# A change to a kernel

A Trainium2 kernel in raw Bass. Each change is traced through the code before it is run; then its result is given, and at the end why.

## The inputs

From the reference program:

~~~python
D_MODEL = 1024
BATCH = 1
SEQ = 256
DEPTH = 2
N_MIXERS = 2
N_HEADS = 8
HEAD_DIM = D_MODEL // N_HEADS
ATTN_WIDTH = N_HEADS * HEAD_DIM
BLOCK = 256
TOPK_BLOCKS = 3
QUERY_CHUNK = 32
CONV_WIDTH = 3
D_FF = int(math.ceil((8 * D_MODEL / 3) / 256) * 256)
N_ATTN_LAYERS = (DEPTH + 1) // 2
N_CONV_LAYERS = DEPTH // 2
EPS = 1e-6
N_A_LAYERS = DEPTH // 2
N_B_LAYERS = DEPTH - N_A_LAYERS
MIX_W = D_MODEL
MEM_LEN = 256
MEM_HEADS = 4
MEM_HEAD_DIM = 64
MEM_W = MEM_HEADS * MEM_HEAD_DIM
SEQ_MIX_W = MIX_W - MEM_W
HGRN_EXPAND = 128
HGRN_HEADS = SEQ_MIX_W // HGRN_EXPAND
HGRN_DK = HGRN_EXPAND
HGRN_DV = SEQ_MIX_W // HGRN_HEADS
HGRN_CHUNK = 64
SB_HEAD_DIM = 64
SB_HEADS = SEQ_MIX_W // SB_HEAD_DIM
SB_BLOCK = 128
A_IN_W = 4 * SEQ_MIX_W + MEM_W
B_IN_W = SEQ_MIX_W + MEM_W
N_GROUPS = 4
EXPERTS_PER_GROUP = 4
N_EXPERTS = N_GROUPS * EXPERTS_PER_GROUP
TOP_K_IN_GROUP = 2
D_EXPERT = 256
DEEPNORM_ALPHA = (2 * DEPTH) ** 0.25
DEEPNORM_BETA = (8 * DEPTH) ** -0.25
def setup_inputs(seed=0):
    out = dict(first_inputs(seed))
    for name, value in second_inputs(seed + 1).items():
        if name != "x":
            out[name + "_2"] = value
    return out
def setup_inputs(seed=0):
    import zlib
    import numpy as np
    out = dict(_drawn_inputs(seed))
    spreads = {}
    factors = {'norm_mix': 3.464,
     'norm_ffn': 4.515,
     'q_gain': 8.0,
     'k_gain': 8.0,
     'mem_2': 3.461,
     'a_gnorm_2': 8.0,
     'w_mem_kv_2': 2.999,
     'b_group_2': 8.0,
     'b_router_2': 8.0}
    for name, (base, spread) in spreads.items():
        noise = np.random.default_rng([zlib.crc32(name.encode()), seed]).standard_normal(out[name].shape)
        drawn = base * np.exp(spread * noise) if base else spread * noise
        out[name] = __import__('jax').numpy.asarray(drawn.astype(out[name].dtype))
    for name, factor in factors.items():
        out[name] = (out[name] * factor).astype(out[name].dtype)
    return out
~~~

## The kernel

This version passes the check below. Parts that the changes do not touch are left out, as marked.

~~~python
# ... lines 1 to 3 stand in the diff
F32 = mybir.dt.float32
F32R = mybir.dt.float32r
U8 = mybir.dt.uint8
I32 = mybir.dt.int32
ALU = mybir.AluOpType
ACT = mybir.ActivationFunctionType
AX = mybir.AxisListType
P = 128
S = 256
TT = S // P
D = 1024
KT = D // P
NC = 512
UK = 4
RAW = 6
SPL = 3
DEPTH = 2
HEADS = 8
FF = 2816
FW = 256
NFF = FF // FW
NEXP = 16
GRP = 4
NTILE = NEXP + GRP
MIX = 768
HG = MIX // P
# ... lines 30 to 33 left out
class Count:
    def __init__(self, sem):
        self.sem, self.n, self.per, self.it = sem, 0, 0, None
    def value(self, ahead=0):
        return self.n + ahead if self.it is None else self.it * self.per + (self.n + ahead)
    def up(self, by=1):
        self.n += by
        return self.value()
# ... lines 42 to 67 left out
PLAN = stream_plan()
# ... lines 69 to 71 left out
def build(nc, A, out):
    ctx = ExitStack()
    with ctx:
        def sb(name, shape, dt=F32):
            return ctx.enter_context(nc.sbuf_tensor(name, shape, dt))
        def sem(name):
            return ctx.enter_context(nc.semaphore(name))
        raw = [sb(f"raw{i}", [P, UK, NC]) for i in range(RAW)]
        wh = [sb(f"w_high{i}", [P, UK, NC], F32R) for i in range(SPL)]
        wl = [sb(f"w_low{i}", [P, UK, NC], F32R) for i in range(SPL)]
        xs = sb("x_rows", [P, TT, D])
# ... lines 83 to 88 stand in the diff
        ah = sb("act_high", [P, 2, S], F32R)
        al = sb("act_low", [P, 2, S], F32R)
        ident = sb("ident", [P, P])
# ... lines 92 to 94 left out
        mlev = sb("mask_levels", [P, 8, P], U8)
        cols = sb("cols", [P, NCOL])
# ... lines 97 to 103 stand in the diff
        rwr = sb("router_parts", [P, KT, 40], F32R)
# ... lines 105 to 109 left out
        sfx = W[:, 6 * 256:12 * 256].rearrange("p (h t) -> p h t", h=HG)
        qd = W[:, 12 * 256:18 * 256].rearrange("p (h t) -> p h t", h=HG)
        kd = W[:, 18 * 256:24 * 256].rearrange("p (h t) -> p h t", h=HG)
        scD = W[:, 24 * 256:30 * 256].rearrange("p (h t) -> p h t", h=HG)
        scX = W[:, 30 * 256:33 * 256].rearrange("p (h t) -> p h t", h=HG)
# ... lines 115 to 132 left out
        ps = ctx.enter_context(nc.psum_tensor("ps", [P, 8, 512], F32))
# ... lines 134 to 138 left out
        ada_first = [sem(f"ada_first{i}") for i in range(6)]
# ... lines 140 to 145 stand in the diff
        act_step = sem("act_step")
        dve_step = sem("dve_step")
# ... lines 148 to 151 left out
        mod_taken = sem("mod_taken")
# ... lines 153 to 157 left out
        xt_ready = sem("xt_ready")
        v_ready = sem("v_ready")
        hh_ready = sem("hh_ready")
        h_ready = sem("h_ready")
        lin_evac = sem("lin_evac")
# ... lines 163 to 166 left out
        x_ready = sem("x_ready")
        s_ready = sem("s_ready")
        nmax_ready = sem("nmax_ready")
        e_ready = sem("e_ready")
        p_ready = sem("p_ready")
        pt_ready = sem("pt_ready")
        pt_evac = sem("pt_evac")
        o_ready = sem("o_ready")
        oh_ready = sem("oh_ready")
        ol_ready = sem("ol_ready")
# ... lines 177 to 186 left out
        qk_in = sem("qk_in")
        dk_ready = sem("dk_ready")
        lev_scores = sem("lev_scores")
        lev_taken = sem("lev_taken")
        exp_ready = sem("exp_ready")
# ... lines 192 to 218 left out
        y_half = sem("y_half")
# ... lines 220 to 225 stand in the diff
        first_halves = [cring[:, 0, :, :], cring[:, 1, :, :],
# ... lines 227 to 239 left out
        def moba_wave(w):
            heads = []
            for h in (2 * w, 2 * w + 1):
                q, k, v = FT[:, h, :], FT[:, 8 + h, :], tv[:, :, h * P:(h + 1) * P]
                heads.append(dict(
# ... lines 245 to 251 stand in the diff
                r = slice(64 * a, 64 * a + 64)
                q, k = FT[r, 18 + w, :], mk[r, l, w, :]
                v = mv[:, l, :, 128 * w + 64 * a:128 * w + 64 * a + 64]
# ... lines 255 to 262 stand in the diff
        MOBA = [moba_wave(w) for w in range(HEADS // 2)]
        MEM = [[mem_wave(l, w) for w in range(2)] for l in range(2)]
# ... lines 265 to 274 stand in the diff
        def out_of(w, m, banks):
            return ps[:, banks["outs"] + w % 2, 0:S * m["nb"]].rearrange("p (b t) -> p b t", t=S)
# ... lines 277 to 301 left out
        def half_heads(u):
            return slice(3 * u, 3 * u + 3)
        def level_bank(l, u):
            return 4 + 2 * u
        @block.sync
        def _(sp):
# ... lines 308 to 334 left out
            def columns(w, c0, width):
                v = w.rearrange("(k p) n -> p k n", p=P)
                for k in (0, UK):
                    load(v[:, k:k + 2, c0:c0 + width], v[:, k + 2:k + 4, c0:c0 + width],
                         lambda r: r[:, 0:2, 0:width], lambda r: r[:, 2:4, 0:width])
                    n[0] += 1
# ... lines 341 to 346 left out
            def gate_up(wg, wu, c0, j):
                g, u = (w.rearrange("(k p) n -> p k n", p=P) for w in (wg, wu))
                for q, k in enumerate((0, UK)):
                    load(g[:, k:k + UK, c0], u[:, k:k + UK, c0],
                         lambda r: r[:, :, 0:FW], lambda r: r[:, :, FW:2 * FW], j + q)
            def down(wd, c0, j):
                d = wd[c0, :].rearrange("(k p) (h n) -> p k h n", p=P, h=2)
                load(d[:, 0, :, :], d[:, 1, :, :], lambda r: r[:, 0:2, :], lambda r: r[:, 2:4, :], j)
# ... lines 355 to 418 left out
            for c in range(2):
                columns(A["w_out"][0], c * NC, NC)
# ... lines 421 to 432 stand in the diff
            for c0, w in ((0, 512), (512, 256), (768, 512), (1280, 256)):
# ... lines 434 to 446 left out
        def _(pool):
# ... lines 448 to 450 left out
                def chunk(c):
                    for q in range(2):
                        pool.wait_ge(ada_used, used.up())
                        pool.dma_start(cring[:, q, :, :], v[:, q * UK:(q + 1) * UK, bass.ds(c * NC, NC)]) \
                            .then_inc(ada_loaded[q], 16)
# ... lines 456 to 469 left out
# ... lines 470 to 475 stand in the diff
# ... lines 476 to 480 left out
            def router_rows(layer):
# ... lines 482 to 485 left out
                pool.dma_start(rbias[:, 0:4], A["b_group_2"][layer:layer + 1, :].to_broadcast([P, 4])) \
# ... lines 487 to 493 stand in the diff
            for dst, src in ((mstrict, "k_strict"), (nstrict, "k_nstrict"), (nones, "k_nones")):
                pool.dma_start(dst, A[src]).then_inc(row_loaded, 16)
# ... lines 496 to 502 stand in the diff
                for t in range(TT):
                    pool.tensor_tensor(xs[:, t, :], xs[:, t, :], lnv[:, 0, :], ALU.mult).then_inc(pool_step, 1)
                    pool.wait_ge(pool_step, pst.up())
                    pool.tensor_tensor(xs[:, t, :], xs[:, t, :], lnv[:, 1, :], ALU.add).then_inc(ln_applied if t else pool_step, 1)
# ... lines 507 to 516 left out
        def _(act):
# ... lines 518 to 533 left out
            def ahead(upto):
                while n[0] < upto + SPL:
                    split()
                    n[0] += 1
# ... lines 538 to 585 left out
            def transposed():
                for g in range(4):
                    act.wait_ge(xt_ready, xt.up())
                    act.activation(hh[:, 2 * g:2 * g + 2, :], bank_k(g), ACT.Copy).then_inc(hh_ready, 1)
                    hhr.up()
# ... lines 591 to 603 left out
            def chunk_ready(ph, c):
                ahead(PLAN[ph] + 2 * c + 1)
                act.wait_ge(unit_used, PLAN[ph] + 2 * c + 2)
# ... lines 607 to 619 left out
            def head_out(src, dst):
                act.wait_ge(o_ready, orr.up())
                act.activation(dst, src, ACT.Copy).then_inc(oh_ready, 1)
                act.wait_ge(oh_ready, ohr.up())
# ... lines 624 to 683 left out
# ... lines 684 to 690 stand in the diff
                    silr.up()
                def high():
                    act.wait_ge(at_ready, atr.up())
                    act.activation(ah[:, :, :], ps[:, 2, :].rearrange("p (k t) -> p k t", k=2), ACT.Copy).then_inc(ah_ready, 1)
                    ahr.up()
                def chunk(j):
                    high()
                    split(j)
                    silu()
                    split(j + 1, True)
                    split(j + 2)
# ... lines 702 to 704 left out
# ... lines 705 to 716 stand in the diff
            ffn("ffn0", NFF)
# ... lines 718 to 734 left out
            for g in range(2):
                act.activation(hh[:, 4 * g:4 * g + 4, :], Z[:, 1024 * g:1024 * g + 1024].rearrange("p (k t) -> p k t", k=4), ACT.Copy).then_inc(hh_ready, 1)
# ... lines 737 to 747 stand in the diff
                act.activation(mv[:, l, :, :].rearrange("p b m -> p (b m)"), pair(1, 2).rearrange("p a b -> p (a b)"), ACT.Copy).then_inc(lin_evac, 1)
# ... lines 749 to 755 stand in the diff
                act.wait_ge(lin_evac if last else act_step, (evac if last else step).up())
            def rows(c0, w):
# ... lines 758 to 824 stand in the diff
                act.wait_ge(row_loaded, rows_need)
                act.activation(rwh, rw, ACT.Copy).then_inc(rw_high, 1)
# ... lines 827 to 1020 left out
        def _(dve):
# ... lines 1022 to 1035 left out
            def ahead(upto):
                while n[0] < upto + SPL:
                    split()
                    n[0] += 1
            rtr, xrd, x0r = Count(root_ready), Count(x_ready), Count(x0_ready)
            xn, xt, v, hhr, hr = Count(xn_ready), Count(xt_ready), Count(v_ready), Count(hh_ready), Count(h_ready)
            accd, usedd = Count(ada_acc), Count(ada_used)
            rows_in = [0]
            dve.memset(st[:, 60:61], EPS).then_inc(dve_step, 1)
# ... lines 1045 to 1050 stand in the diff
                dve.memset(group_ids[:, GRP + g:GRP + g + 1], float(GRP * g)).then_inc(dve_step, 1)
                dve.wait_ge(dve_step, step.up())
            dve.wait_ge(cols_loaded, 16)
            dve.tensor_scalar(st[:, 62:63], cols[:, C_QG:C_QG + 1], P ** -0.5, None, ALU.mult).then_inc(dve_step, 1)
# ... lines 1055 to 1123 left out
            def transposed_plain():
                for g in range(4):
                    low(g)
                xt.n += 4
# ... lines 1128 to 1161 left out
            def maxima(waves, banks, w):
                dve.wait_ge(s_ready, sr.up())
                b, m = w % 2, waves[w]
                s = score_banks(w, banks)
                for t, (c0, c1) in enumerate(m["spans"]):
                    dve.tensor_reduce(
                        st[:, 8 + 4 * b + t:12 + 4 * b:2], s[:, :, c0:c1], AX.X, ALU.max, negate=True).then_inc(nmax_ready if t else dve_step, 1)
                    dve.wait_ge(nmax_ready if t else dve_step, (nmx if t else step).up())
# ... lines 1170 to 1246 left out
            mod_cols(0, 1, 3)
# ... lines 1248 to 1253 stand in the diff
                    for t in range(TT):
                        sil = Z[:, t * FW:(t + 1) * FW]
                        up = ps[:, t, FW:2 * FW]
                        dve.scalar_tensor_tensor(
                            Z[:, 512 + t * FW:512 + (t + 1) * FW], sil, weight(t, c), up, ALU.mult, ALU.mult).then_inc(act_ready, 1)
# ... lines 1259 to 1264 left out
                def chunk(c, j, between=None):
                    low_part()
                    if between:
                        between()
                    split(j)
                    split(j + 1)
                    product(c)
                    split(j + 2)
# ... lines 1273 to 1276 left out
                n[0] += 2
# ... lines 1278 to 1287 stand in the diff
                with looped(dve, loops - peeled, per) as it:
# ... lines 1289 to 1342 left out
            transposed_mod(*mod(1))
# ... lines 1344 to 1384 stand in the diff
            dve.wait_ge(scores_cleared, 1)
            ohr.up(2)
            def take(l, u):
                o, hs = level_bank(l, u), half_heads(u)
                if l == 0:
# ... lines 1390 to 1420 stand in the diff
# ... lines 1421 to 1424 left out
            def outs_scaled(a):
                dve.wait_ge(rs_ready, rsr.up())
                dve.tensor_tensor(two_heads(sfx, a), two_heads(pfx, a), two_heads(kd, a), ALU.mult).then_inc(v_ready, 1)
                dve.wait_ge(v_ready, v.up())
            def outs_low(a):
# ... lines 1430 to 1445 stand in the diff
# ... lines 1446 to 1498 left out
            def done():
                dve.wait_ge(dve_step, step.up())
# ... lines 1501 to 1694 left out
        def _(pe):
            lsp, used = Count(l_split), Count(unit_used)
            n = [0]
            def mm3(o, h1, l1, h2, l2, start, stop):
                pe.matmul(o, h1, h2, start=start, stop=False, skip_group_check=True)
                pe.matmul(o, h1, l2, start=False, stop=False, skip_group_check=True)
                return pe.matmul(o, l1, h2, start=False, stop=stop, skip_group_check=True)
            def unit_rows(u, bank, k0, w, first, last, rows0=False, fresh=()):
# ... lines 1703 to 1714 left out
                i.then_inc(unit_used, 1)
                used.up()
# ... lines 1717 to 1730 stand in the diff
            lin = [0]
            def chunk(kind, w=NC, fresh=False, between=None):
                if lin[0] >= 2:
                    pe.wait_ge(lin_evac, evac.up())
                pair = 2 * (lin[0] % 2)
# ... lines 1736 to 1755 left out
            def transposes(src):
                for g in range(4):
                    for k in range(2):
                        for t in range(TT):
                            c = (2 * g + k) * P
                            i = pe.transpose(ps[:, 4 + g, k * S + t * P:k * S + (t + 1) * P], src[:, t, c:c + P], ident[:, :])
                    i.then_inc(xt_ready, 1)
                    xt.up()
            usedd, msum, mtk = Count(ada_used), Count(mod_sums), Count(mod_taken)
            ft_acc = FT[:, :, :].rearrange("p (c a) t -> p c (a t)", a=2)
            def keep_busy(count, bank):
                for _ in range(count):
                    pe.matmul(ps[:, bank, 0:P], ones[:, :], ident[:, :], start=True, stop=True)
# ... lines 1769 to 1896 left out
# ... lines 1897 to 1903 stand in the diff
                        u = n[0] + j + q
                        for t in range(TT):
                            for k in range(UK):
                                bank_of_h(fresh and t == 0, k)
                                tok = slice(t * P, (t + 1) * P)
# ... lines 1909 to 1942 left out
                turn()
# ... lines 1944 to 1950 stand in the diff
                        gate_up(3 * r)
# ... lines 1952 to 1963 left out
            def ffn_gate(layer):
                pe.wait_ge(ada_used, usedd.up(4))
                mod_gate(layer, 1, 0)
# ... lines 1967 to 1982 left out
            pe.wait_ge(mod_taken, mtk.up(2))
# ... lines 1984 to 1986 left out
# ... lines 1987 to 2049 stand in the diff
                unit_features(n[0], 2, 2, UK * q, q == 0, q == 1)
                for t in range(TT):
                    for k in range(UK):
                        tok = slice(t * P, (t + 1) * P)
                        i = mm3(ps[:, 3, t * S:(t + 1) * S], hh[:, UK * q + k, tok], hl[:, UK * q + k, tok],
                                wh[n[0] % SPL][:, k, 256:512], wl[n[0] % SPL][:, k, 256:512],
                                q == 0 and k == 0 and t == 0, q == 1 and k == UK - 1)
# ... lines 2057 to 2066 stand in the diff
                q, b = divmod(r, blocks)
                if b == 0:
                    if q == 0:
                        pe.wait_ge(lin_evac, evac.up())
                    pe.wait_ge(l_split, lsp.up())
                u, cs = n[0] % SPL, slice(b * P, (b + 1) * P)
# ... lines 2073 to 2076 left out
                if b == blocks - 1:
                    j.then_inc(unit_used, 1)
                    used.up()
                    n[0] += 1
# ... lines 2081 to 2093 stand in the diff
                        h = 3 * u + j
                        if l < 8:
                            for t in range(TT):
                                tok = slice(t * P, (t + 1) * P)
                                c = (j % 2) * S + t * P
                                i = pe.matmul(ps[:, o + j // 2, c:c + P], kk[:, h, tok], (qd if l else q)[:, h, tok], start=True, stop=True)
                        else:
# ... lines 2101 to 2108 stand in the diff
            def head_squares(a):
                pe.wait_ge(exp_ready, exr.up())
                i = pe.matmul(ps[:, a, :], ones[:, :], two_heads(qd, a).rearrange("p a t -> p (a t)"), start=True, stop=True)
                i.then_inc(sq_sum, 1)
# ... lines 2113 to 2119 stand in the diff
                pe.matmul(o[:, P:S], v0, scX[:, h, :], start=True, stop=False, skip_group_check=True)
# ... lines 2121 to 2236 left out
                def turn():
                    pe.wait_ge(act_ready, acr.up())
                    for k in range(2):
                        i = pe.transpose(ps[:, 1, k * P:(k + 1) * P], Z[:, 512 + k * P:512 + (k + 1) * P], ident[:, :])
                    i.then_inc(at_ready, 1)
                    atr.up()
# ... lines 2243 to 2380 left out
    A = {name: nc.dram_tensor(f"in_{name}", a.shape, _mybir.dt.from_np(a.dtype), kind="ExternalInput").ap()
         for name, a in give.items()}
# ... lines 2383 to 2386 left out
~~~

## The check

Each version is built for the chip and then run in the instruction-level simulator with its race detector on. The run must end, and the outputs must be finite and agree with the reference within bounds. A version can fail by a data race, a semaphore race, a deadlock, NaN or inf, wrong values, a read of memory that it has not written, or a refusal by the build. The simulator fills memory that was never written with NaN and refuses most reads of bytes that still belong to an earlier tile.

## Change 1, to the kernel above

~~~diff
--- before.py
+++ after.py
@@ -1,3 +1,4 @@
+import math
 from contextlib import ExitStack, contextmanager
 import concourse.bass as bass
 from concourse import mybir
@@ -83,6 +84,9 @@
         hh = sb("h_high", [P, KT, S], F32R)
         hl = sb("h_low", [P, KT, S], F32R)
         FT = sb("features", [P, 20, S])
+        features_at = nc.sbuf_base - 20 * S * 4
+        mem_h, mem_l = (nc.alloc_sbuf_tensor_at(name, [P, KT, S], F32R, offset=features_at + i * KT * S * 4)
+                        for i, name in enumerate(("mem_t_high", "mem_t_low")))
         tv = sb("rows", [P, TT, D])
         W = sb("scratch", [P, 41 * 256])
         Z = sb("small", [P, 8 * 256])
@@ -97,7 +101,7 @@
         scol = sb("silu_c", [P, 8])
         modA = sb("mod_scale", [P, 16])
         modB = sb("mod_shift", [P, 16])
-        st = sb("stats", [P, 64])
+        st = sb("stats", [P, 65])
         gate = sb("gates", [P, TT, NEXP])
         group_ids = sb("group_ids", [P, 2 * GRP])
         over_base = sb("over_base", [P, 1], I32)
@@ -140,6 +144,9 @@
         ada_loaded = [sem(f"ada_loaded{i}") for i in range(2)]
         row_loaded = sem("row_loaded")
         mem_loaded = sem("mem_loaded")
+        mem_turned = sem("mem_turned")
+        mem_high = sem("mem_high")
+        mem_low = sem("mem_low")
         h_split = sem("h_split")
         l_split = sem("l_split")
         unit_used = sem("unit_used")
@@ -220,6 +227,7 @@
         scaled0 = sem("scaled0")
         scattered = sem("scattered")
         scores_cleared = sem("scores_cleared")
+        late_taken = sem("late_taken")
         row1_ready = sem("row1_ready")
         block = ctx.enter_context(nc.Block())
         used_until = PLAN["end"]
@@ -245,7 +253,7 @@
                     scores=((0, P, q[:, 0:P], k[:, 0:P]), (P, 3 * P, q[:, P:S], k[:, 0:S])),
                     masked=(0, 2 * P), outs=((0, S, v[:, 0, :], 0), (P, S, v[:, 1, :], 2 * P))))
             return dict(heads=heads, w=3 * P, spans=((0, P), (P, 3 * P)), turns=((0, 0), (P, P), (2 * P, 2 * P)),
-                        blk=2 * w, nb=2, rows=P, turned=[W[:, o * 256:o * 256 + 1024] for o in (16, 20)])
+                        blk=2 * w, nb=2, rows=P, turned=[W[:, o * 256:o * 256 + 1024].rearrange("p (a c) -> p a c", a=2) for o in (16, 20)])
         def mem_wave(l, w):
             heads = []
             for a in range(2):
@@ -255,8 +263,8 @@
                 heads.append(dict(
                     scores=((0, S, q[:, 0:P], k), (S, 2 * S, q[:, P:S], k)), masked=(),
                     outs=((0, S, v[:, 0, :], 0), (0, S, v[:, 1, :], 2 * P))))
-            places = [W[:, o * 256:o * 256 + 1024] for o in (16, 20)] if l else \
-                [FT[:, 12:16, :].rearrange("p k t -> p (k t)"), W[:, 6 * 256:10 * 256]]
+            places = [W[:, o * 256:o * 256 + 1024].rearrange("p (a c) -> p a c", a=2) for o in (16, 20)] if l else \
+                [FT[:, 12:16, :].rearrange("p (a k) t -> p a (k t)", a=2), tv[:, :, 0:NC]]
             return dict(heads=heads, w=4 * P, spans=((0, S), (S, 2 * S)),
                         turns=((0, 0), (P, 2 * P), (2 * P, P), (3 * P, 3 * P)), blk=HG + w, nb=1, rows=64,
                         turned=places)
@@ -265,10 +273,12 @@
         def prob(w):
             return Z[:, (w % 2) * 1024:(w % 2 + 1) * 1024].rearrange("p (a c) -> p a c", a=2)
         def turned(w, m):
-            return m["turned"][w % 2].rearrange("p (a c) -> p a c", a=2)
+            return m["turned"][w % 2]
         LATE_BANKS = dict(scores=(0, 2), turned=4, outs=6)
         EARLY_BANKS = dict(scores=(6, 4), turned=0, outs=2)
-        MEM_BANKS = dict(scores=(4, 4), turned=6, outs=4)
+        MEM_BANKS = dict(scores=(4, 6))
+        def mem_out(w):
+            return ps[:, 4 + 2 * w:5 + 2 * w, 0:S]
         def score_banks(w, banks):
             o = banks["scores"][w % 2]
             return ps[:, o:o + 2, :]
@@ -421,12 +431,12 @@
             dense_ffn(1)
             for l in range(DEPTH):
                 columns(A["w_mem_kv_2"][l], 0, NC)
-            for c0, c1 in ((MIX, None), (MIX + 512, 4 * MIX), (0, None), (512, 2 * MIX + 512), (2 * MIX, None), (3 * MIX, None)):
+            for c0, c1 in ((4 * MIX, MIX), (MIX + FW, None), (0, None), (NC, 2 * MIX + NC), (2 * MIX, None), (3 * MIX, None)):
                 if c1 is None:
                     columns(A["a_w_in_2"][0], c0, NC)
                 else:
                     two_columns(A["a_w_in_2"][0], c0, c1)
-            columns(A["a_w_in_2"][0], 3 * MIX + 512, FW)
+            columns(A["a_w_in_2"][0], 3 * MIX + NC, FW)
             for c in range(2):
                 columns(A["w_o_2"][0], c * NC, NC)
             moe(0)
@@ -470,6 +480,8 @@
             pool.wait_ge(x_ready, xrd.up(2))
             gate_rows(1)
             ada(1, 8, 12)
+            pool.wait_ge(xt_ready, 16)
+            pool.dma_start(tv[:, :, :], A["mem_2"].rearrange("b (t p) d -> p (b t) d", p=P)).then_inc(mem_loaded, 16)
             pool.wait_ge(x_ready, xrd.up(2))
             olr = Count(ol_ready)
             pool.memset(scD, 0.0).then_inc(scores_cleared, 1)
@@ -487,7 +499,6 @@
                     .then_inc(row_loaded, 16)
                 pool.dma_start(rbias[:, 4:20], A["b_router_2"][layer:layer + 1, :].to_broadcast([P, 16])) \
                     .then_inc(row_loaded, 16)
-            pool.dma_start(tv[:, :, :], A["mem_2"].rearrange("b (t p) d -> p (b t) d", p=P)).then_inc(mem_loaded, 16)
             pool.wait_ge(ol_ready, olr.up(len(MOBA) + 1 + 3))
             ln_rows("mix", 0)
             router_rows(0)
@@ -496,7 +507,7 @@
             pst, lnd = Count(pool_step), Count(ln_applied)
             def apply_rows(turns):
                 pool.wait_ge(x_ready, xrd.up())
-                pool.wait_ge(xt_ready, 4 * turns)
+                pool.wait_ge(xt_ready, 4 * turns - 4)
                 if turns != 8:
                     pool.wait_ge(window_ready, 2 if turns == 7 else GRP + 4)
                 pool.wait_ge(row_loaded, ROWS[turns])
@@ -684,7 +695,11 @@
             wo("wo0")
             norm_first(1, 3)
             silr, atr, ahr = Count(sil_ready), Count(at_ready), Count(ah_ready)
-            def ffn(ph, chunks):
+            mtn = Count(mem_turned)
+            def mem_part(g):
+                act.wait_ge(mem_turned, mtn.up())
+                act.activation(mem_h[:, 2 * g:2 * g + 2, :], ps[:, 3, :].rearrange("p (k t) -> p k t", k=2), ACT.Copy).then_inc(mem_high, 1)
+            def ffn(ph, chunks, with_mem=False):
                 def silu():
                     act.wait_ge(unit_used, used.up())
                     act.activation(Z[:, 0:512].rearrange("p (t n) -> p t n", t=2), ps[:, 0:2, 0:FW], ACT.Silu).then_inc(sil_ready, 1)
@@ -705,12 +720,18 @@
                 silu()
                 split(1, True)
                 n[0] += 2
-                loops = (chunks - 1) // 2
+                peeled = 6 if with_mem else 0
+                for c in range(1, 1 + peeled):
+                    chunk(0)
+                    n[0] += 3
+                    if c >= 3:
+                        mem_part(c - 3)
+                loops = (chunks - 1 - peeled) // 2
                 with looped(act, loops, {hsp: 6, used: 6, silr: 2, atr: 2, ahr: 2}):
                     chunk(0)
                     chunk(3)
                 n[0] += 6 * loops
-                for _ in range(chunks - 1 - 2 * loops):
+                for _ in range(chunks - 1 - peeled - 2 * loops):
                     chunk(0)
                     n[0] += 3
                 high()
@@ -737,11 +758,12 @@
                 hhr.up()
             wo("wout")
             norm_first(1, 7)
-            ffn("ffn1", NFF)
+            ffn("ffn1", NFF, True)
             ahead(PLAN["mem"])
             act.wait_ge(x_ready, xrd.up())
-            transposed()
             for l in range(DEPTH):
+                if l:
+                    transposed()
                 chunk_ready("mem", l)
                 act.activation(mk[:, l, :, :].rearrange("p b m -> p (b m)"), pair(0, 1).rearrange("p a b -> p (a b)"), ACT.Copy).then_inc(act_step, 1)
                 act.wait_ge(act_step, step.up())
@@ -749,7 +771,6 @@
                 act.wait_ge(lin_evac, evac.up())
                 lin[0] += 1
             ahead(PLAN["a_in"])
-            transposed()
             def features(b0, nb, func, last=True, skip=0, scale=1.0):
                 src = pair().rearrange("p a (b t) -> p (a b) t", t=S)[:, skip:skip + nb, :]
                 act.activation(FT[:, b0:b0 + nb, :], src, func, scale=scale).then_inc(lin_evac if last else act_step, 1)
@@ -758,67 +779,91 @@
                 act.activation(tv[:, :, c0:c0 + w], pair()[:, :, 0:w], ACT.Copy).then_inc(lin_evac, 1)
                 act.wait_ge(lin_evac, evac.up())
             exr, dkr, upd = Count(exp_ready), Count(qk_in), Count(sums_ready)
+            levs, lat = Count(lev_scores), Count(late_taken)
             def done(c):
                 act.wait_ge(unit_used, PLAN["a_in"] + 2 * c + 2)
             def mem_turn_out(w):
                 act.wait_ge(pt_ready, ptr.up())
-                act.activation(turned(w, MEM[0][w]), ps[:, 6:8, :], ACT.Copy).then_inc(pt_evac, 1)
+                act.activation(turned(w, MEM[0][w]), ps[:, 4 + 2 * w:6 + 2 * w, :], ACT.Copy).then_inc(pt_evac, 1)
                 act.wait_ge(pt_evac, pte.up())
+            def late_take(l, u):
+                act.wait_ge(lev_scores, 2 * l + u + 1)
+                o, hs = level_bank(l, u), half_heads(u)
+                if l < 8:
+                    m = 2 ** (l - 1)
+                    for b in range(0, P, 2 * m):
+                        i = act.activation(
+                            scD[b:b + m, hs, :].rearrange("p h (c t) -> p (h c) t", c=2)[:, :, b + m:b + 2 * m],
+                            ps[b:b + m, o:o + 2, :].rearrange("p a (b t) -> p (a b) t", t=P)[:, 0:HG, b + m:b + 2 * m], ACT.Copy)
+                        if b + 2 * m < P:
+                            i.then_inc(act_step, 1)
+                            act.wait_ge(act_step, step.up())
+                else:
+                    i = act.activation(scX[:, hs, :], ps[:, o, 0:3 * P].rearrange("p (h t) -> p h t", t=P), ACT.Copy)
+                i.then_inc(late_taken, 1)
+                act.wait_ge(late_taken, lat.up())
             chunk_ready("a_in", 0)
-            features(6, 4, ACT.Copy)
-            lin[0] += 1
-            chunk_ready("a_in", 1)
-            features(10, 2, ACT.Copy, last=False)
-            features(18, 2, ACT.Copy, skip=2, scale=64 ** -0.5)
+            features(18, 2, ACT.Copy, last=False, scale=64 ** -0.5)
+            features(6, 2, ACT.Copy, skip=2)
             lin[0] += 1
             act.preload_act_table_set("natural_log_exp_and_others")
+            ahead(PLAN["a_in"] + 3)
+            exps(MEM[0], MEM_BANKS, 0)
+            exps(MEM[0], MEM_BANKS, 1)
+            done(1)
+            features(8, 4, ACT.Copy)
+            lin[0] += 1
+            ahead(PLAN["a_in"] + 4)
             act.wait_ge(qk_in, dkr.up())
             act.activation(kd, kd, ACT.Exp).then_inc(act_step, 1)
             act.wait_ge(act_step, step.up())
             act.activation(kd, kd, ACT.Ln, bias=1.0).then_inc(exp_ready, 1)
             act.wait_ge(exp_ready, exr.up())
-            ahead(PLAN["a_in"] + 4)
-            exps(MEM[0], MEM_BANKS, 0)
+            mem_turn_out(0)
+            ahead(PLAN["a_in"] + 5)
             act.wait_ge(qk_in, dkr.up())
-            act.activation(FT[:, 6:12, :], sfx, ACT.Exp, scale=-1.0).then_inc(exp_ready, 1)
+            act.activation(FT[:, 6:12, :], sfx, ACT.Exp, bias=st[:, 64:65], scale=-1.0).then_inc(exp_ready, 1)
             act.wait_ge(exp_ready, exr.up())
+            mem_turn_out(1)
             ahead(PLAN["a_in"] + 6)
-            exps(MEM[0], MEM_BANKS, 1)
             act.wait_ge(sums_ready, upd.up())
             act.activation(pfx, pfx, ACT.Exp).then_inc(act_step, 1)
             act.wait_ge(act_step, step.up())
             act.activation(W[:, 18 * 256:18 * 256 + 1512], W[:, 18 * 256:18 * 256 + 1512], ACT.Exp).then_inc(exp_ready, 1)
             act.wait_ge(exp_ready, exr.up())
+            act.preload_act_table_set("silu_and_others")
             done(2)
             features(0, 4, ACT.Silu)
             lin[0] += 1
             ahead(PLAN["a_in"] + 7)
-            mem_turn_out(0)
+            head_out(mem_out(0), FT[:, 18:19, :])
             done(3)
             features(4, 2, ACT.Silu, last=False)
             act.activation(tv[:, :, 512:768], pair(1, 2).rearrange("p a (t n) -> p (a t) n", t=TT), ACT.Copy).then_inc(lin_evac, 1)
             act.wait_ge(lin_evac, evac.up())
             lin[0] += 1
-            ahead(PLAN["a_in"] + 8)
-            mem_turn_out(1)
+            head_out(mem_out(1), FT[:, 19:20, :])
             ahead(PLAN["a_in"] + 9)
-            head_out(out_of(0, MEM[0][0], MEM_BANKS), FT[:, 18:19, :])
             done(4)
             rows(0, 512)
             lin[0] += 1
-            ahead(PLAN["a_in"] + 10)
-            head_out(out_of(1, MEM[0][1], MEM_BANKS), FT[:, 19:20, :])
             ahead(PLAN["a_in"] + 11)
             done(5)
             features(12, 4, ACT.Silu)
             lin[0] += 1
             ahead(PLAN["a_in"] + 13)
+            for u in range(2):
+                late_take(6, u)
+            for u in range(2):
+                late_take(7, u)
             done(6)
             features(16, 2, ACT.Silu)
             lin[0] += 1
-            act.preload_act_table_set("natural_log_exp_and_others")
             act.activation(hh[:, HG:HG + 2, :], FT[:, 18:20, :], ACT.Copy).then_inc(hh_ready, 1)
             hhr.up()
+            for u in range(2):
+                late_take(8, u)
+            act.preload_act_table_set("natural_log_exp_and_others")
             ahead(PLAN["wo1"])
             rwc = Count(rw_high)
             def router_high(rows_need):
@@ -1045,6 +1090,8 @@
             dve.wait_ge(dve_step, step.up())
             dve.memset(st[:, 61:62], LN_EPS).then_inc(dve_step, 1)
             dve.wait_ge(dve_step, step.up())
+            dve.memset(st[:, 64:65], -0.5 * math.log(P)).then_inc(dve_step, 1)
+            dve.wait_ge(dve_step, step.up())
             for g in range(GRP):
                 dve.memset(group_ids[:, g:g + 1], float(GRP - g)).then_inc(dve_step, 1)
                 dve.wait_ge(dve_step, step.up())
@@ -1248,6 +1295,11 @@
             rms_apply()
             transposed_mod(*mod(1))
             silr, acr, ahr, asp = Count(sil_ready), Count(act_ready), Count(ah_ready), Count(a_split)
+            mhi = Count(mem_high)
+            def mem_rest(g):
+                dve.wait_ge(mem_high, mhi.up())
+                dve.tensor_tensor(mem_l[:, 2 * g:2 * g + 2, :], ps[:, 3, :].rearrange("p (k t) -> p k t", k=2),
+                                  mem_h[:, 2 * g:2 * g + 2, :].bitcast(F32), ALU.subtract).then_inc(mem_low, 1)
             def ffn(ph, chunks, weight, extra=None, first_extra=None):
                 def product(c, r=0):
                     dve.wait_ge(sil_ready, silr.up())
@@ -1278,10 +1330,12 @@
                 loops = (chunks - 1) // 2
                 peeled = 0
                 if first_extra:
-                    for r in range(2):
-                        chunk(1 + r, 0, lambda: first_extra(r))
+                    for r in range(6):
+                        chunk(1 + r, 0, (lambda: first_extra(r)) if r < 2 else None)
                         n[0] += 3
-                    peeled = 1
+                        if r >= 2:
+                            mem_rest(r - 2)
+                    peeled = 3
                 per = {hsp: 6, lsp: 6, silr: 2, acr: 4, ahr: 2, asp: 2}
                 if extra:
                     per.update({accd: 12, usedd: 4})
@@ -1344,41 +1398,38 @@
             ffn("ffn1", NFF, lambda t, c: 1.0, first_extra=lambda r: ada(1, 10 + r, acc_of(1, 10 + r)))
             mod_gate(1, 0)
             add_gated(1, "mem")
+            ahead(PLAN["mem"] + 1)
             transposed_plain()
-            for l in range(DEPTH):
-                ahead(PLAN["mem"] + 2 * l + 1)
+            ahead(PLAN["mem"] + 3)
             ahead(PLAN["a_in"])
-            transposed_plain()
             exr, dkr, dqr = Count(exp_ready), Count(qk_in), Count(dk_ready)
             upd = Count(sums_ready)
             levs, levt = Count(lev_scores), Count(lev_taken)
             q, f, kk, g = FT[:, 0:6, :], FT[:, 6:12, :], FT[:, 6:12, :], FT[:, 12:18, :]
+            ahead(PLAN["a_in"] + 2)
+            maxima(MEM[0], MEM_BANKS, 0)
+            maxima(MEM[0], MEM_BANKS, 1)
             ahead(PLAN["a_in"] + 3)
+            probs(MEM[0], 0)
+            probs(MEM[0], 1)
             dve.wait_ge(lin_evac, 16)
             dve.scalar_tensor_tensor(kd, f, -1.0, f, ALU.mult, ALU.min).then_inc(qk_in, 1)
             dve.wait_ge(qk_in, dkr.up())
+            ahead(PLAN["a_in"] + 4)
             dve.wait_ge(exp_ready, exr.up())
+            dve.scalar_tensor_tensor(sfx, f, 0.0, kd, ALU.max, ALU.add).then_inc(qk_in, 1)
+            dve.wait_ge(qk_in, dkr.up())
             dve.scalar_tensor_tensor(pfx, f, 0.0, kd, ALU.min, ALU.subtract).then_inc(dve_step, 1)
             dve.wait_ge(dve_step, step.up())
-            dve.scalar_tensor_tensor(sfx, f, 0.0, kd, ALU.max, ALU.add).then_inc(qk_in, 1)
-            dve.wait_ge(qk_in, dkr.up())
-            ahead(PLAN["a_in"] + 4)
-            maxima(MEM[0], MEM_BANKS, 0)
             ahead(PLAN["a_in"] + 5)
             for m in (1, 2, 4, 8, 16, 32):
                 pairs = block_decay(m).rearrange("p h (b c) -> p h b c", c=2)
                 dve.tensor_tensor(block_decay(2 * m), pairs[:, :, :, 0], pairs[:, :, :, 1],
                                   ALU.add).then_inc(sums_ready if m == 32 else dve_step, 1)
                 dve.wait_ge(sums_ready if m == 32 else dve_step, (upd if m == 32 else step).up())
-            probs(MEM[0], 0)
-            ahead(PLAN["a_in"] + 6)
-            maxima(MEM[0], MEM_BANKS, 1)
-            probs(MEM[0], 1)
             ahead(PLAN["a_in"] + 7)
+            dve.wait_ge(exp_ready, exr.up(2))
             dve.wait_ge(lin_evac, 18)
-            dve.tensor_scalar(q, q, P ** -0.5, None, ALU.mult).then_inc(dve_step, 1)
-            dve.wait_ge(dve_step, step.up())
-            dve.wait_ge(exp_ready, exr.up(2))
             dve.tensor_tensor(qd, q, pfx, ALU.mult).then_inc(dk_ready, 1)
             dve.wait_ge(dk_ready, dqr.up())
             ahead(PLAN["a_in"] + 9)
@@ -1390,31 +1441,34 @@
                     dve.copy_predicated(
                         scD[:, hs, :].rearrange("p h (c t) -> p (h c) t", c=2), mlev[:, l:l + 1, :].to_broadcast([P, HG, P]),
                         ps[:, o:o + 2, :].rearrange("p a (b t) -> p (a b) t", t=P)[:, 0:HG, :]).then_inc(lev_taken, 1)
-                elif l < 8:
+                else:
                     m = 2 ** (l - 1)
                     dve.copy_predicated(
                         later(scD[:, hs, :].rearrange("p h (c t) -> p (h c) t", c=2), m),
                         mlev[:, l:l + 1, 0:P // 2].rearrange("p a (b m) -> p a b m", m=m).to_broadcast([P, HG, P // (2 * m), m]),
                         later(ps[:, o:o + 2, :].rearrange("p a (b t) -> p (a b) t", t=P)[:, 0:HG, :], m)).then_inc(lev_taken, 1)
-                else:
-                    dve.tensor_copy(scX[:, hs, :], ps[:, o, 0:3 * P].rearrange("p (h t) -> p h t", t=P)).then_inc(lev_taken, 1)
                 dve.wait_ge(lev_taken, levt.up())
-            for l in range(9):
+            SPLITS_IN = {(3, 0): 10, (4, 0): 11, (5, 1): 12, (7, 0): 13}
+            for l in range(8):
                 m = 2 ** max(l - 1, 0)
                 for u in range(2):
                     hs = half_heads(u)
                     dve.wait_ge(lev_scores, levs.up())
-                    if 1 <= l < 8:
+                    if l:
                         qb, ka, nb = halves(qd[:, hs, :], m)[:, :, 1, :], halves(kk[:, hs, :], m)[:, :, 0, :], 3 * S // (2 * m)
                         dve.tensor_tensor(qb, qb, pair_decay(m, hs, 0).to_broadcast([P, nb, m]), ALU.mult).then_inc(dve_step, 1)
                         dve.wait_ge(dve_step, step.up())
                         dve.tensor_tensor(ka, ka, pair_decay(m, hs, 1).to_broadcast([P, nb, m]), ALU.mult).then_inc(dk_ready, 1)
                         dve.wait_ge(dk_ready, dqr.up())
-                    take(l, u)
-                    if (l, u) in ((0, 1), (4, 0)):
-                        ahead(PLAN["a_in"] + (10 if l == 0 else 11))
-            ahead(PLAN["wo1"] - 2)
+                    if l < 6:
+                        take(l, u)
+                    if (l, u) in SPLITS_IN:
+                        ahead(PLAN["a_in"] + SPLITS_IN[l, u])
+            dve.wait_ge(hh_ready, hhr.up())
+            dve.tensor_tensor(hl[:, HG:HG + 2, :], FT[:, 18:20, :], hh[:, HG:HG + 2, :].bitcast(F32), ALU.subtract).then_inc(ol_ready, 1)
+            dve.wait_ge(ol_ready, olr.up())
             dve.wait_ge(lin_evac, 21)
+            ahead(PLAN["wo1"])
             for a in range(3):
                 dve.wait_ge(exp_ready, exr.up())
                 for b in range(2):
@@ -1430,16 +1484,12 @@
                 dve.wait_ge(hh_ready, hhr.up())
                 dve.tensor_tensor(two_heads(hl, a), two_heads(sfx, a), two_heads(hh, a).bitcast(F32), ALU.subtract).then_inc(ol_ready, 1)
                 dve.wait_ge(ol_ready, olr.up())
-            dve.wait_ge(hh_ready, hhr.up())
-            dve.tensor_tensor(hl[:, HG:HG + 2, :], FT[:, 18:20, :], hh[:, HG:HG + 2, :].bitcast(F32), ALU.subtract).then_inc(ol_ready, 1)
-            dve.wait_ge(ol_ready, olr.up())
             outs_scaled(0)
             outs_scaled(1)
             outs_low(0)
             outs_scaled(2)
             outs_low(1)
             outs_low(2)
-            ahead(PLAN["wo1"])
             stat = Count(stat_ready)
             lnd, r1r, sc0 = Count(ln_applied), Count(row1_ready), Count(scaled0)
             def post_norm(after, last=False):
@@ -1717,14 +1767,14 @@
             def bank_of_h(fresh, k):
                 if fresh and k % 2 == 0:
                     pe.wait_ge(h_ready, hr.up())
-            def unit_features(u, b0, nb, k0, first, last, fresh=False):
+            def unit_features(u, b0, nb, k0, first, last, fresh=False, x=(hh, hl)):
                 for b in range(nb):
                     o = ps[:, b0 + b // 2, (b % 2) * S:(b % 2 + 1) * S]
                     for k in range(UK):
                         bank_of_h(fresh and b == 0, k)
                         c0 = 0
                         cs = slice(c0 + b * P, c0 + (b + 1) * P)
-                        i = mm3(o, wh[u % SPL][:, k, cs], wl[u % SPL][:, k, cs], hh[:, k0 + k, :], hl[:, k0 + k, :],
+                        i = mm3(o, wh[u % SPL][:, k, cs], wl[u % SPL][:, k, cs], x[0][:, k0 + k, :], x[1][:, k0 + k, :],
                                 first and k == 0 and b % 2 == 0, last and k == UK - 1)
                 return i
             evac, r0r = Count(lin_evac), Count(row0_ready)
@@ -1897,7 +1947,18 @@
             transposes(tv)
             pe.wait_ge(mod_taken, mtk.up())
             acr, atr, asp = Count(act_ready), Count(at_ready), Count(a_split)
-            def ffn(ph, chunks, fresh=True, before_last=None):
+            mlo = Count(mem_low)
+            def mem_turn(g):
+                if g:
+                    pe.wait_ge(mem_low, mlo.up())
+                else:
+                    pe.wait_ge(mem_loaded, 16)
+                for k in range(2):
+                    for t in range(TT):
+                        c = (2 * g + k) * P
+                        i = pe.transpose(ps[:, 3, k * S + t * P:k * S + (t + 1) * P], tv[:, t, c:c + P], ident[:, :])
+                i.then_inc(mem_turned, 1)
+            def ffn(ph, chunks, fresh=True, before_last=None, with_mem=False):
                 def gate_up(j, fresh=False):
                     for q in range(2):
                         pe.wait_ge(l_split, lsp.up())
@@ -1944,7 +2005,14 @@
                 gate_up(0)
                 down(2, False, False)
                 n[0] += 3
-                loops, rest = divmod(chunks - 3, 2)
+                peeled = 4 if with_mem else 0
+                for g in range(peeled):
+                    turn()
+                    gate_up(0)
+                    mem_turn(g)
+                    down(2, False, False)
+                    n[0] += 3
+                loops, rest = divmod(chunks - 3 - peeled, 2)
                 with looped(pe, loops, {lsp: 6, used: 6, acr: 4, atr: 2, asp: 2}):
                     for r in range(2):
                         turn()
@@ -1987,63 +2055,59 @@
             keep_busy(26, 0)
             pe.wait_ge(xn_ready, xn.up())
             transposes(tv)
-            ffn("ffn1", NFF, before_last=lambda: ffn_gate(1))
-            keep_busy(32, 2)
-            pe.wait_ge(x_ready, 4)
-            pe.wait_ge(mem_loaded, 16)
-            transposes(tv)
+            ffn("ffn1", NFF, before_last=lambda: ffn_gate(1), with_mem=True)
+            pe.wait_ge(mod_taken, mtk.up())
+            pe.wait_ge(mem_low, mlo.up())
             for l in range(DEPTH):
-                if True:
-                    pe.wait_ge(lin_evac, evac.up())
+                if l:
+                    pe.wait_ge(x_ready, 4)
+                    transposes(xs)
+                pe.wait_ge(lin_evac, evac.up())
                 pair = 2 * (lin[0] % 2)
                 for q in range(2):
                     pe.wait_ge(l_split, lsp.up())
-                    unit_features(n[0], pair, 2, UK * q, q == 0, q == 1, l == 0)
+                    unit_features(n[0], pair, 2, UK * q, q == 0, q == 1, x=(mem_h, mem_l))
                     for t in range(TT):
                         for k in range(UK):
                             tok = slice(t * P, (t + 1) * P)
                             u = n[0]
-                            i = mm3(ps[:, pair + 1, t * S:(t + 1) * S], hh[:, UK * q + k, tok], hl[:, UK * q + k, tok],
+                            i = mm3(ps[:, pair + 1, t * S:(t + 1) * S], mem_h[:, UK * q + k, tok], mem_l[:, UK * q + k, tok],
                                     wh[u % SPL][:, k, 256:512], wl[u % SPL][:, k, 256:512],
                                     q == 0 and k == 0 and t == 0, q == 1 and k == UK - 1)
                     i.then_inc(unit_used, 1)
                     used.up()
                     n[0] += 1
                 lin[0] += 1
-            transposes(xs)
             def mem_scores(w):
-                if w:
-                    pe.wait_ge(e_ready, er.up())
-                else:
-                    pe.wait_ge(lin_evac, 16)
                 for a, m in enumerate(MEM[0][w]["heads"]):
                     for c0, c1, x, y in m["scores"]:
-                        i = pe.matmul(ps[:, 4 + a, c0:c1], x, y, start=True, stop=True, skip_group_check=True)
+                        i = pe.matmul(ps[:, 4 + 2 * w + a, c0:c1], x, y, start=True, stop=True, skip_group_check=True)
                 i.then_inc(s_ready, 1)
                 sr.up()
+            def both_scores():
+                pe.wait_ge(lin_evac, 15)
+                mem_scores(0)
+                mem_scores(1)
+                er.up(2)
             def mem_turns(w):
                 pe.wait_ge(p_ready, pr.up())
-                if w:
-                    pe.wait_ge(pt_evac, pte.value(1))
                 for a in range(2):
                     for x, y in MEM[0][w]["turns"]:
-                        i = pe.transpose(ps[:, 6 + a, y:y + P], prob(w)[:, a, x:x + P], ident[:, :])
+                        i = pe.transpose(ps[:, 4 + 2 * w + a, y:y + P], prob(w)[:, a, x:x + P], ident[:, :])
                 i.then_inc(pt_ready, 1)
                 ptr.up()
             def mem_outs(w):
-                if w == 0:
-                    pe.wait_ge(e_ready, er.up())
                 pe.wait_ge(pt_evac, pte.up())
                 for a, m in enumerate(MEM[0][w]["heads"]):
                     for q, (t0, t1, val, c0) in enumerate(m["outs"]):
-                        i = pe.matmul(ps[64 * a:64 * a + 64, 4 + w, t0:t1], val, turned(w, MEM[0][w])[:, a, c0:c0 + t1 - t0],
+                        i = pe.matmul(ps[64 * a:64 * a + 64, 4 + 2 * w, t0:t1], val, turned(w, MEM[0][w])[:, a, c0:c0 + t1 - t0],
                                       start=q == 0, stop=q == 1, skip_group_check=True)
                 i.then_inc(o_ready, 1)
                 orr.up()
             chunk("features", fresh=True)
-            chunk("features")
-            chunk("features", between=lambda: mem_scores(0))
-            mem_scores(1)
+            chunk("features", between=both_scores)
+            chunk("features", between=lambda: mem_turns(0))
+            mem_turns(1)
             pe.wait_ge(lin_evac, evac.up())
             for q in range(2):
                 pe.wait_ge(l_split, lsp.up())
@@ -2057,10 +2121,22 @@
                 i.then_inc(unit_used, 1)
                 used.up()
                 n[0] += 1
-                mem_turns(q)
+                mem_outs(q)
             lin[0] += 1
-            chunk("rows", between=lambda: mem_outs(0))
-            mem_outs(1)
+            pe.wait_ge(lin_evac, evac.up())
+            unit_rows(n[0], lambda t: ps[:, t, :], 0, NC, True, False)
+            n[0] += 1
+            def value_rows(t):
+                if t == 0:
+                    pe.wait_ge(l_split, lsp.up())
+                u, tok = n[0] % SPL, slice(t * P, (t + 1) * P)
+                for k in range(UK):
+                    i = mm3(ps[:, t, :], hh[:, UK + k, tok], hl[:, UK + k, tok], wh[u][:, k, :], wl[u][:, k, :], False, k == UK - 1)
+                if t:
+                    i.then_inc(unit_used, 1)
+                    used.up()
+                    n[0] += 1
+                    lin[0] += 1
             def gate_block(i):
                 c, r = divmod(i, 8)
                 blocks = 2 if c else 4
@@ -2081,13 +2157,15 @@
                     lin[0] += q
             dqr, exr = Count(dk_ready), Count(exp_ready)
             q, kk = FT[:, 0:6, :], FT[:, 6:12, :]
-            levs, levt = Count(lev_scores), Count(lev_taken)
+            levs, levt, lat = Count(lev_scores), Count(lev_taken), Count(late_taken)
             pe.wait_ge(oh_ready, len(MOBA) + len(MEM[0]))
             for l in range(9):
                 for u in range(2):
                     if l >= 2 or l == u == 0:
                         pe.wait_ge(dk_ready, dqr.up())
-                    if l >= 1:
+                    if l >= 7:
+                        pe.wait_ge(late_taken, lat.up())
+                    elif l >= 1:
                         pe.wait_ge(lev_taken, levt.up())
                     o = level_bank(l, u)
                     for j in range(3):
@@ -2101,8 +2179,11 @@
                             i = pe.matmul(ps[:, o, j * P:(j + 1) * P], kk[:, h, 0:P], qd[:, h, P:S], start=True, stop=True)
                     i.then_inc(lev_scores, 1)
                     levs.up()
-                    if 2 * l + u < 12:
-                        gate_block(2 * l + u)
+                    piece = 2 * l + u
+                    if piece < 2:
+                        value_rows(piece)
+                    elif piece < 14:
+                        gate_block(piece - 2)
             olr.up()
             pe.wait_ge(lin_evac, lin[0])
             exr.n = 3
@@ -2113,7 +2194,7 @@
                 sqs.up()
             for h in range(HG):
                 if h % 3 == 0:
-                    pe.wait_ge(lev_taken, levt.up())
+                    pe.wait_ge(late_taken, lat.up())
                 o = ps[:, 4 + h // 2, (h % 2) * S:(h % 2 + 1) * S]
                 v0, v1 = (tv[:, t, h * P:(h + 1) * P] for t in range(TT))
                 pe.matmul(o[:, 0:P], v0, scD[:, h, 0:P], start=True, stop=True, skip_group_check=True)
~~~

### Trace

1. Inventory, in diff order.
- `math` import. `mem_t_high`/`mem_t_low` are laid over `features` (FT blocks 0-7 and 8-15). `st` grows to 65 columns.
- New semaphores `mem_turned`, `mem_high`, `mem_low`, `late_taken`.
- `turned` places: W[16..], FT[12:16], and `tv[:, :, 0:NC]` for memory wave 1. `MEM_BANKS` scores (4, 6); `mem_out(w)` is bank 4+2w.
- Load order of `a_w_in_2` columns. Pool loads `mem_2` into tv after `xt_ready` 16; `apply_rows` waits for 4*turns-4.
- ACT, DVE and PE: `ffn1` peels trips and interleaves memory transposes through bank 3.
- ACT, DVE and PE: the memory projection reads the alias; `a_in` chunks are reordered; the levels are shared between DVE and ACT; the q scaling becomes an Exp bias; the sfx/pfx order changes.
- PE: `value_rows` pieces sit among the levels.

2. Alias and widths. FT is 20*256*4 = 20480 bytes a partition; each alias is 8*256*4 = 8192, so two end at 16384, inside FT. `features_at` is taken right after FT is allocated. The accumulators named through `ft_acc` are placed by lines left out, so their overlap with blocks 0-15 cannot be settled here. `turned` has shape [P, 2, 512] in all four places.

3. Trip counts in `ffn1`, NFF = 11. ACT: 10 trips = 6 peeled + 2 loops of 2. DVE: loops 5, peeled 3, so 2 loops after 6 trips. PE: chunks-3 = 8 = 4 peeled + 2 loops of 2. All agree. `mem_part(c - 3)` gives g = 0..3 for c = 3..6; `mem_rest(r - 2)` gives g = 0..3 for r = 2..5.

4. Is bank 3 shared without order? `mem_turn(g)` increments `mem_turned`; ACT reads after `act.wait_ge(mem_turned, mtn.up())`; DVE reads after `mem_high`; PE rewrites only after `mem_low` g. The fourth `mem_low` is awaited before the projection. The three engines take turns, and ACT's and DVE's reads do not meet. A cycle? `mem_turn(g)` needs `mem_rest(g-1)`, which comes after `product` of the earlier chunk, already fed by PE's earlier gates. Closed.

5. Projection without the former x_ready wait in front of l = 0. Banks 0-1: the last `turn()` waits for `act_ready`, which DVE's product sends. The added `mod_taken` wait stands before the first projection matmul. `transposes(xs)`, into banks 4-7, has kept `pe.wait_ge(x_ready, 4)`. One set of transposes leaves the xt/hh/h counts on every engine: `transposed()` runs once, `transposed_plain()` once, and fresh `bank_of_h` waits occur for one set. Closed on the printed lines.

6. Memory attention. The old `lin_evac` 16 was reached at a_in chunk 1, so chunk 0 gives 15, the count in `both_scores`; FT[18:20] is written before FT[6:8], with an `act_step` wait between. Wave w scores go to banks 4+2w and 5+2w. `mem_turns(w)` waits for `p_ready`, which follows maxima and exps of that wave. `mem_turn_out(w)` reads the same two banks, and `mem_outs(w)` waits for `pt_evac`. The levels reuse banks 4-7 after `oh_ready`. tv[0:512] is rewritten by `rows(0, 512)` after `head_out(mem_out(1))`, which waited for `o_ready`. Closed.

7. DVE 16 in `dve.wait_ge(lin_evac, 16)`: `features(8, 4)` completes FT 6-11. The count 18 covers q in FT 0-5, and 21 covers the gate. Agreed.

8. New bias `st[:, 64:65]`: written by DVE at the start, with its own `dve_step` wait. ACT reads it after a later `qk_in` from DVE, so the write is complete. exp(-x - 0.5 ln 128) carries the factor that q lost. Both l = 0 (q) and later levels (qd) multiply by kk, so the scale holds.

9. The decay sums. New DVE order: first `kd` with `qk_in` to 1; then `exp_ready` 1 is awaited; then
`dve.scalar_tensor_tensor(sfx, f, 0.0, kd, ALU.max, ALU.add).then_inc(qk_in, 1)`, taking `qk_in` to 2; then
`dve.scalar_tensor_tensor(pfx, f, 0.0, kd, ALU.min, ALU.subtract).then_inc(dve_step, 1)`.
Here `f = FT[:, 6:12, :]`. So pfx reads FT 6-11 after `qk_in` has reached 2.

10. ACT in the same stretch: `qk_in` 1 awaited, Exp and Ln on kd, `exp_ready` sent, `mem_turn_out(0)`, `ahead(PLAN["a_in"] + 5)`, then
`act.wait_ge(qk_in, dkr.up())`, value 2, and at once
`act.activation(FT[:, 6:12, :], sfx, ACT.Exp, bias=st[:, 64:65], scale=-1.0)`.
This overwrites the same FT 6-11. Does anything make ACT wait for pfx? Its completion goes only to `dve_step`, on which no printed ACT wait in this stretch stands. `mem_turn_out` depends on PE and on probs, both before sfx. The split in `ahead` precedes the `qk_in` wait and deals in weight units. DVE's later `ahead` and `sums_ready` come after ACT's write in ACT's own order.

11. Does the former order show what closed it? The removed block had pfx first, awaited through `dve_step`, and only then sfx with `qk_in`; so `qk_in` 2 implied that f was no longer read. The swap takes that away. The engines run in parallel and meet only through semaphores, as the Trainium skill states in its architecture overview. Sending `qk_in` at sfx's completion lets ACT start while DVE is about to issue, or is inside, pfx. The order is absent whatever the timing; late ACT work from `mem_turn_out` may hide the values, but not the missing edge.

12. Remaining places. `late_take` for l = 6..8: ACT waits for `lev_scores` 2l+u+1, PE waits for `late_taken` from l = 7, and DVE's `take` stops at l = 5. DVE's l = 6 and 7 multiplies wait for `lev_scores`, hence for the PE reads. Counts: 6 late takes; PE consumes 4 in levels 7 and 8 and 2 at h = 0 and 3. `value_rows` 0 and 1 at pieces 0 and 1 close chunk 4; `gate_block` 0..11 at pieces 2..13. No cycle appears.

13. Weighing. The FT accumulator overlap rests on unseen lines. The unordered pair of step 10, DVE's read of FT 6-11 for pfx against ACT's Exp write to the same bytes, follows from printed lines and holds on every schedule. The race detector is expected to report it, ahead of any check of outputs.

Verdict before the run: it fails with a data race (chance of passing: 4 in 100).

### Result

The version failed with a data race.

~~~text
RaceCondition: Single-core race (core 0)
WRITE(features) without proper synchronization with prior op READ(features) which is DVE instruction #541, but this WRITE is only synchronized with DVE instructions through #540.
Prior Instruction I-3936 : DVE TensorScalarPtr wait:S[qk_in]>=2 out=[dt.float32@scratch_set:[[10496, 128], [1, 1536]]] in=[dt.float32@features_set+1536:[[5120, 128], [1, 1536]], 0, dt.float32@scratch_set+4608:[[10496, 128], [1, 1536]]] op0=AluOpType.min reverse0=False op1=AluOpType.subtract reverse1=False apply_transpose=False is_tensor_scalar_addr=False is_scalar_tensor_tensor=True is_tensor_tensor_scan=False negate_second_output=False  update:S[dve_step]++1
Current Instruction I-1922 : ACT Activation wait:S[qk_in]>=2 out=[dt.float32@features_set+1536:[[5120, 128], [1, 1536]]] in=[dt.float32@scratch_set+1536:[[10496, 128], [1, 1536]], dt.float32@stats_set+64:[[65, 128], [1, 1]], -1, 0] func=ActivationFunctionType.Exp  update:S[exp_ready]++1
  Fi
~~~

## Trying a fix

Steps 9 to 11 found this. DVE instruction #541 (I-3936, `min` then `subtract`) is `pfx`; ACT's I-1922 is the Exp over `features_set+1536`, that is FT block 6 onward. Its wait `qk_in>=2` reaches only #540, `sfx`. The finding's last line is cut.

~~~diff
--- before.py
+++ after.py
@@ -1418,8 +1418,8 @@
             ahead(PLAN["a_in"] + 4)
             dve.wait_ge(exp_ready, exr.up())
+            dve.scalar_tensor_tensor(pfx, f, 0.0, kd, ALU.min, ALU.subtract).then_inc(dve_step, 1)
+            dve.wait_ge(dve_step, step.up())
             dve.scalar_tensor_tensor(sfx, f, 0.0, kd, ALU.max, ALU.add).then_inc(qk_in, 1)
             dve.wait_ge(qk_in, dkr.up())
-            dve.scalar_tensor_tensor(pfx, f, 0.0, kd, ALU.min, ALU.subtract).then_inc(dve_step, 1)
-            dve.wait_ge(dve_step, step.up())
             ahead(PLAN["a_in"] + 5)
             for m in (1, 2, 4, 8, 16, 32):
~~~

DVE now awaits `pfx` through `dve_step` before it issues `sfx`, so `qk_in` 2 follows both reads of FT 6-11. No count changes, and ACT gives DVE `exp_ready` 1 before it waits for `qk_in` 2, so no cycle arises. The remaining risk is a fault later in the changed levels or attention that the race hid; the printed waits there balance, which favours a pass. Chance of passing: 88 in 100.

The patched version passed the check.

The pass confirms that this pair was the fault, and that no second one lay behind it in the simulator; the patched version was not run on a chip. The patch cures the fault: ACT's Exp now starts only after both reads of `f`. It gives up the change's early release of that Exp, which was the fault itself, and keeps the rest of the change.

## Why change 1 failed

A semaphore count covers only the work that is complete when it is reached. The increment that releases ACT's overwrite of `f` must therefore be ordered after every DVE read of `f` is complete. Before the change, `pfx` came first and was awaited through `dve_step`, so the increment on `sfx` vouched for both reads.

The rule is the message's, and the Trainium skill's architecture overview agrees: unsynchronised access to the same memory is a real hazard. On a chip `pfx` could therefore read exponentials in place of `f`; whether the timing does so is not run.

The trace in hindsight. The trace's verdict and the forecast of the try were right. Steps 9 to 11 decided it, before the run.

Step 2 left the `ft_acc` overlap open because the lines are left out, and step 5 rested partly on counters not fully printed. The patched version keeps the alias, the bank 3 turns, the late takes and the value rows, so for the simulator its pass settles those doubts.

To carry over. When two instructions that read one buffer are swapped, check which of them carries the semaphore increment that releases another engine's overwrite of that buffer: it must be sent only after the last read is complete.
